# Two-layer S5, attention and delta-rule network with mixture of experts

A Trainium2 kernel in raw Bass, and a series of changes to it. Each change is traced through the code, then its result is given.

The kernel runs 256 tokens of width 1024 through two layers. Each layer projects the transposed activations `xT`, runs an S5 scan, a softmax attention branch and a chunked delta-rule branch, and normalises the result. Layer 0 then has a dense gated feed-forward block, and layer 1 has eight experts of which each token uses two, with a second pass if an expert has more than 128 tokens. The sync engine streams weight chunks into ring slots, the tensor engine writes the eight PSUM banks of `ps`, and the scalar and vector engines evacuate them. Explicit semaphores with running counts order the engines against each other, and `Order` objects make an engine wait for its own results.

## The inputs

The reference program's inputs, by name, type and shape:

~~~text
x: float32 [1, 256, 1024]
w_in: float32 [2, 1024, 2956]
w_out: float32 [2, 1024, 1024]
s5_lam_re: float32 [2, 16, 64]
s5_lam_im: float32 [2, 16, 64]
s5_log_dt: float32 [2, 16]
s5_b_re: float32 [2, 16, 64, 16]
s5_b_im: float32 [2, 16, 64, 16]
s5_c_re: float32 [2, 16, 16, 64]
s5_c_im: float32 [2, 16, 16, 64]
s5_d: float32 [2, 16, 16]
s5_glu_w: float32 [2, 256, 256]
s5_glu_b: float32 [2, 256]
gdn_conv_w: float32 [2, 4, 1152]
gdn_a_log: float32 [2, 6]
gdn_dt_bias: float32 [2, 6]
gdn_norm_w: float32 [2, 64]
ln1_g: float32 [2, 1024]
ln1_b: float32 [2, 1024]
ln2_g: float32 [2, 1024]
ln2_b: float32 [2, 1024]
ffn_w_gate: float32 [1, 1024, 3584]
ffn_w_up: float32 [1, 1024, 3584]
ffn_w_down: float32 [1, 3584, 1024]
moe_router: float32 [1, 1024, 8]
moe_w_gate: float32 [1, 8, 1024, 3584]
moe_w_up: float32 [1, 8, 1024, 3584]
moe_w_down: float32 [1, 8, 3584, 1024]
~~~

## The kernel

This version passes the check below. Parts that the changes do not touch are left out, as marked.

~~~python
from contextlib import ExitStack
import numpy as np
import concourse.bass as bass
from concourse import mybir
ALU = mybir.AluOpType
ACT = mybir.ActivationFunctionType
F32 = mybir.dt.float32
I32 = mybir.dt.int32
AX_X = mybir.AxisListType.X
P = 128
D = 1024
T = 256
L = 2
NB = T // P
KT = D // P
S5W, MBW, GDW = 256, 384, 384
HD = 64
NH = 6
CH = 64
NC = T // CH
ST = 8
FF = 3584
FC = FF // 512
NE = 8
ALPHA = float((2 * L) ** 0.25)
SCALE = HD ** -0.5
NEG = -1.0e30
C_U, C_Q, C_K, C_V = 0, 256, 640, 1024
C_G, C_Z = 1408, 2560
IN_COLS = 2956
ZAB = IN_COLS - C_Z
WIN = [(0, 512), (512, 512), (1024, 384), (1408, 512), (1920, 512), (2432, 524)]
SLOT = KT * 524
SLOTS = 4
NSLOT = 7
PER_LAYER = len(WIN) + 2
N_DENSE = 3 * FC
FIRST = [0, PER_LAYER + N_DENSE]
N_PRE = 2 * PER_LAYER + N_DENSE
EXP = 3 * FC
# ... lines 41 to 43 left out
CO = {n: 128 * i for i, n in enumerate(_names)}
C_REV = 128 * len(_names)
C_EPS6, C_EPS5, C_HPI, C_ONE = C_REV + 8, C_REV + 9, C_REV + 10, C_REV + 11
CW = C_REV + 12
# ... lines 48 to 52 left out
    def put(name, v):
        c[:, CO[name]:CO[name] + P] = v
# ... lines 55 to 70 left out
PO, PW = {}, 0
# ... lines 72 to 75 left out
ZS = (NSLOT - SLOTS) * SLOT
ZF = 9248
O_BP, O_CP, O_M, O_S = 0, 2304, 4352, 8448
O_PT = 0
O_DT, O_U, O_T, O_A, O_MM, O_LA = 0, 1536, 3072, 4608, 6144, 9216
O_SQ, O_RN, O_TG = 4608, 6144, 7680
O_SIG = 12032
O_QKV, O_Z = 0, 2304
O_UT, O_QKM, O_MV, O_CIN, O_Y, O_GW = 3072, 3584, 5120, 5888, 8224, 8736
O_KV, O_KG, O_KD, O_UP, O_WT, O_VP, O_O, O_ST = 3072, 4608, 5376, 6144, 6912, 7680, 8448, 3072
O_SG, O_H, O_HT, O_XG, O_P, O_PW, O_PWT, O_YE, O_FA = 0, 1024, 2048, 3072, 4096, 4352, 4608, 4864, 5888
def build(nc, x_in, w_in, w_out, consts, params, s5_b, glu_w, ln, wg, wu, wd, mg, mu, md, out):
    ctx = ExitStack()
    with ctx:
        def sb(name, cols, dt=F32):
            return ctx.enter_context(nc.sbuf_tensor(name, [P, cols], dt))
        sems = {}
        def sem(name):
            sems[name] = ctx.enter_context(nc.semaphore(name))
            return sems[name]
# ... lines 96 to 111 left out
        ps = ctx.enter_context(nc.psum_tensor("ps", [P, 8, 512], F32))
        def C(name, rows=slice(0, P)):
            return cst[rows, CO[name]:CO[name] + P]
        ident = C("ident")
        def slot(s):
            return ring[:, s * SLOT:(s + 1) * SLOT] if s < SLOTS else \
                zone_s[:, (s - SLOTS) * SLOT:(s - SLOTS + 1) * SLOT]
        def zs(o, n):
            return zone_s[:, o:o + n]
        def zf(o, n):
            return zone_f[:, o:o + n]
# ... lines 123 to 141 left out
        def by_pair(o):
            return zs(o, 1536).rearrange("p (i c) -> p i c", i=12)
        tg, dt_, U, Tm, A = by_pair(O_TG), by_pair(O_DT), by_pair(O_U), by_pair(O_T), by_pair(O_A)
        M = [by_pair(O_MM), by_pair(O_MM + 1536)]
        LA = zs(O_LA, 3072).rearrange("p (i w c) -> p i w c", i=12, w=2)
# ... lines 147 to 153 left out
        S = zf(O_ST, 384).rearrange("p (j e) -> p j e", j=3)
# ... lines 155 to 164 left out
        def sm(a, n):
            return small[:, a:a + n]
# ... lines 167 to 174 left out
        def by_bh(t):
            return t.rearrange("p (r j b) -> p b j r", r=2, j=3)
# ... lines 177 to 222 left out
        DENSE_UNITS = NB * FC
        class Order:
            def __init__(self, eng, s):
                self.eng, self.s, self.n = eng, s, 0
            def __call__(self, ins):
                ins.then_inc(self.s, 1)
                self.n += 1
            def wait(self):
                if self.n:
                    self.eng.wait_ge(self.s, self.n)
            def then(self, ins):
                self(ins)
                self.wait()
        def in_chunk(l, c):
            c0, n = WIN[c]
            return w_in[l].rearrange("(k p) n -> p k n", p=P)[:, :, c0:c0 + n], KT * n
        def wide(w, j):
            return w.rearrange("(k p) f -> p k f", p=P)[:, :, 512 * j:512 * (j + 1)]
        def tall(w, j):
            return w.rearrange("(k p) n -> p k n", p=P)[:, 4 * j:4 * (j + 1), :]
        def slot_wide(s, n=512):
            return slot(s)[:, 0:KT * n].rearrange("p (k n) -> p k n", k=KT)
        def slot_tall(s):
            return slot(s)[:, 0:4096].rearrange("p (k n) -> p k n", k=4)
        block = ctx.enter_context(nc.Block())
        @block.sync
        def _(sp):
            def wait_used(m):
                l = int(m >= FIRST[1])
                c = m - FIRST[l]
                if c < 6:
                    sp.wait_ge(proj_psum, 13 * l + (2, 4, 6, 8, 10, 13)[c])
                elif c == 6:
                    sp.wait_ge(wo_used, l + 1)
                elif c == 7:
                    sp.wait_ge(res_psum, 6 * l + 4)
                else:
                    j, w = divmod(c - PER_LAYER, 3)
                    sp.wait_ge((gate_psum, up_psum, down_done)[w], NB * (j + 1))
            def load(m, dst, src):
                if m >= SLOTS:
                    wait_used(m - SLOTS)
                sp.dma_start(dst, src).then_inc(slot_loaded[m % SLOTS], 16)
# ... lines 266 to 279 left out
            def expert_chunk(e, r):
                j, w = divmod(r, 3)
                src = (mg, mu, md)[w][0, bass.ds(e, 1)].rearrange("one a b -> (one a) b")
                dst = slot_wide(r % NSLOT) if w < 2 else slot_tall(r % NSLOT)
                sp.dma_start(dst, wide(src, j) if w < 2 else tall(src, j)).then_inc(slot_loaded[r % NSLOT], 16)
            for r in range(NSLOT):
                if r < SLOTS:
# ... lines 287 to 290 left out
            def wait_expert_used(i, r):
                j, w = divmod(r, 3)
                sp.wait_ge((gate_psum, up_psum, down_done)[w], i * FC + (DENSE_UNITS + j + 1))
            def stream(first):
                with sp.Fori(first, first + NE - 1) as i:
                    for r in range(NSLOT, EXP):
                        wait_expert_used(i, r - NSLOT)
                        expert_chunk(i - first, r)
                    for r in range(NSLOT):
                        wait_expert_used(i, r + EXP - NSLOT)
                        expert_chunk(i - (first - 1), r)
                for r in range(NSLOT, EXP):
                    wait_expert_used(first + NE - 1, r - NSLOT)
                    expert_chunk(NE - 1, r)
# ... lines 305 to 316 left out
        def phase_table(eng, step, l):
# ... lines 318 to 320 left out
            step(eng.memset(sin_t[:, :, 0:1], 0.0))
            step.wait()
            cur, nxt = (pr, pi), (qr, qi)
            k = 1
            tmp = zone_s[:, O_BP:O_BP + 2048] if l else zone_s[:, O_M:O_M + 2048]
            while k < T:
# ... lines 327 to 331 left out
                step(tt(b, sin_t[:, :, 0:k], sb_, ALU.mult))
                step.wait()
                step(tt(cos_t[:, :, k:2 * k], a, b, ALU.subtract))
                step.wait()
                step(tt(a, cos_t[:, :, 0:k], sb_, ALU.mult))
                step(tt(b, sin_t[:, :, 0:k], cb, ALU.mult))
                if 2 * k < T:
                    step(tt(t0, cur[0], cur[0], ALU.mult))
                    step(tt(t1, cur[1], cur[1], ALU.mult))
                    step(tt(nxt[1], cur[0], cur[1], ALU.mult))
                    step.wait()
                    step(tt(nxt[0], t0, t1, ALU.subtract))
                    step(eng.tensor_scalar(nxt[1], nxt[1], 2.0, None, ALU.mult))
                step.wait()
                last = tt(sin_t[:, :, k:2 * k], a, b, ALU.add)
                if 2 * k < T:
                    step(last)
                    step.wait()
                cur, nxt = nxt, cur
                k *= 2
# ... lines 352 to 383 left out
        def _(act):
            af = nc.scalar.activation
            step = Order(act, act_step)
            for l in range(L):
                n_x = 2 * l
                for q in range(2):
                    act.wait_ge(xt_psum, 4 * n_x + q + 1)
                    af(xT[:, 2 * q:2 * q + 2, :], ps[:, q, :], ACT.Copy).then_inc(xt_act, 1)
                if l == 0:
                    act.wait_ge(par_loaded, 16)
# ... lines 394 to 400 left out
                def evac(n, *pairs):
                    act.wait_ge(proj_psum, 13 * l + n + 1)
                    for k, (dst, src) in enumerate(pairs):
                        ins = af(dst, src, ACT.Copy)
                        if k == len(pairs) - 1:
                            ins.then_inc(proj_evac, 1)
                        else:
                            step(ins)
                if l:
# ... lines 410 to 426 left out
                for b, bank in ((0, 5), (1, 2)):
                    act.wait_ge(proj_psum, 13 * l + 12 + b)
                    step(af(ab[:, b, :], ps[:, bank, 384:396], ACT.Copy))
                    af(zt[:, b, :], ps[:, bank, 0:384], ACT.Silu).then_inc(proj_evac, 1)
                for c in range(3):
# ... lines 432 to 450 left out
                for h in range(NH):
                    act.wait_ge(pt_psum, NH * l + h + 1)
                    af(pT[:, h, :], ps[:, (7, 0)[h % 2], 0:384], ACT.Copy).then_inc(pt_evac, 1)
                act.wait_ge(gs_psum, l + 1)
                af(gsum, ps[:, 5, 0:48], ACT.Copy).then_inc(gs_evac, 1)
                act.wait_ge(gs_evac, l + 1)
                af(eg, gsum[:, 0:12], ACT.Exp).then_inc(gs_exp, 1)
# ... lines 458 to 467 left out
                for q, bank in enumerate((4, 5, 2)):
                    act.wait_ge(kv_psum, 3 * l + q + 1)
                    dst = zf(O_KV + 512 * q, 512)
                    af(dst, ps[:, bank, :], ACT.Copy).then_inc(kv_evac, 1)
                for n in range(15):
                    act.wait_ge(a_psum, 15 * l + n + 1)
                    g = n % 3
                    if n >= 3:
                        act.wait_ge(xy_psum, 15 * l + n - 2)
                    af(A[:, 4 * g:4 * g + 4, :], ps[:, (2, 5)[n % 2], :], ACT.Copy).then_inc(a_evac, 1)
                for q in range(2):
                    act.wait_ge(w_psum, 2 * l + q + 1)
                    af(wT[:, 2 * q:2 * q + 2 - q, :], ps[:, q, 0:512 - 256 * q], ACT.Copy).then_inc(w_evac, 1)
                for b in range(NB):
                    act.wait_ge(o_ready, NB * l + b + 1)
                    af(osq[:, b, :], o[:, b, :], ACT.Square).then_inc(o_sq, 1)
                    act.wait_ge(o_ss, NB * l + b + 1)
                    af(ss[:, 6 * b:6 * b + 6], ss[:, 6 * b:6 * b + 6], ACT.Sqrt, bias=cst[:, C_EPS6:C_EPS6 + 1],
                       scale=1.0 / HD).then_inc(o_std, 1)
                def norm(n):
                    for b in range(NB):
                        act.wait_ge(ln_var, NB * n + b + 1)
                        af(std[:, b:b + 1], mvar[:, 1:2], ACT.Sqrt, bias=cst[:, C_EPS5:C_EPS5 + 1])\
                            .then_inc(ln_std, 1)
                norm(2 * l)
                for q in range(2):
                    act.wait_ge(xt_psum, 4 * (n_x + 1) + q + 1)
                    af(xT[:, 2 * q:2 * q + 2, :], ps[:, (4, 3)[q], :], ACT.Copy).then_inc(xt_act, 1)
                if l == 0:
                    for u in range(DENSE_UNITS):
                        act.wait_ge(gate_psum, u + 1)
                        if u >= 2:
                            act.wait_ge(h_ready, u - 1)
                        af(sg[u % 2], ps[:, 4, :], ACT.Silu).then_inc(gate_silu, 1)
                        if u >= 1:
                            v = u - 1
                            act.wait_ge(ht_psum, v + 1)
                            if v >= 2:
                                act.wait_ge(down_done, v - 1)
                            af(hT[v % 2], ps[:, 6 + v % 2, :], ACT.Copy).then_inc(ht_evac, 1)
                    v = DENSE_UNITS - 1
                    act.wait_ge(ht_psum, v + 1)
                    act.wait_ge(down_done, v - 1)
                    af(hT[v % 2], ps[:, 6 + v % 2, :], ACT.Copy).then_inc(ht_evac, 1)
                    norm(1)
            act.wait_ge(gate_exp_in, 1)
            af(rt[:, 100:102], rt[:, 98:100], ACT.Exp).then_inc(gate_exp, 1)
            def gathered(n):
                act.wait_ge(xg_psum, n)
                af(xg[:, 0:4, :], ps[:, 2, :], ACT.Copy).then_inc(xg_act, 1)
            def expert(i):
                u0 = i * FC + DENSE_UNITS
                def evac_h(j):
                    act.wait_ge(ht_psum, u0 + (j + 1))
                    act.wait_ge(down_done, u0 + max(j - 1, 0))
                    af(hT[j % 2], ps[:, 6 + j % 2, :], ACT.Copy).then_inc(ht_evac, 1)
                for j in range(FC):
                    act.wait_ge(gate_psum, u0 + (j + 1))
                    act.wait_ge(h_ready, u0 + max(j - 1, 0))
                    af(sg[j % 2], ps[:, 4, :], ACT.Silu).then_inc(gate_silu, 1)
                    if j >= 1:
                        evac_h(j - 1)
                gathered(i * 2 + 3)
                evac_h(FC - 1)
                act.wait_ge(down_done, u0 + FC)
                af(ye[:, 0:512], ps[:, 0, :], ACT.Copy).then_inc(ye_act, 1)
            act.wait_ge(xt_psum, 16)
            gathered(1)
            with act.Fori(0, NE) as i:
                expert(i)
            act.wait_ge(route_ready, 1)
            most = act.value_load(count_i[0:1, 0:1], min_val=0, max_val=T)
            with act.If(most > P):
                with act.Fori(NE, 2 * NE) as i:
                    expert(i)
            for b in range(NB):
                act.wait_ge(ln_var, NB * 3 + b + 1)
                af(std[:, b:b + 1], mvar[:, 1:2], ACT.Sqrt, bias=cst[:, C_EPS5:C_EPS5 + 1]).then_inc(ln_std, 1)
        @block.vector
        def _(dve):
            v_ = nc.vector
            tt, ts, stt = v_.tensor_tensor, v_.tensor_scalar, v_.scalar_tensor_tensor
            step = Order(dve, dve_step)
            def pc(name, l, n):
                return par[:, PO[name] + l * n:PO[name] + (l + 1) * n]
            def s5_parameters():
                N = L * ST
# ... lines 555 to 561 left out
                big = 1.5 * 2.0 ** 23
                step.then(ts(k_, th, float(1 / (2 * np.pi)), big, ALU.mult, ALU.add))
                step.then(ts(k_, k_, -big, None, ALU.add))
                c1 = 6.28125
                c2 = float(np.float32(np.floor((2 * np.pi - c1) * 2 ** 20) / 2 ** 20))
                c3 = float(2 * np.pi - c1 - c2)
                for c in (c1, c2, c3):
                    step.then(stt(th, k_, -c, th, ALU.mult, ALU.add))
                step.then(ts(half, th, 0.5, float(np.float32(1.5707963)), ALU.mult, ALU.min))
                step.then(ts(half, half, -float(np.float32(1.5707963)), None, ALU.max))
                stt(ahalf, half, -1.0, half, ALU.mult, ALU.max).then_inc(s5_reduced, 1)
                step.then(ts(w, a, -100.0, 88.0, ALU.max, ALU.min))
                step.then(ts(w, w, 1.0 / 128, None, ALU.mult))
                fact = 3628800.0
                step.then(ts(e, w, 1.0 / fact, None, ALU.mult))
                for n in range(9, 0, -1):
                    fact = fact / (n + 1)
                    step.then(stt(e, e, 1.0 / fact, w, ALU.add, ALU.mult))
                for _i in range(7):
                    step.then(stt(e, e, 2.0, e, ALU.add, ALU.mult))
                step(ts(rad, e, 1.0, None, ALU.add))
                dve.wait_ge(s5_sines, 2)
                step.then(tt(t0, sh, sh, ALU.mult))
                step.then(ts(t0, t0, -2.0, None, ALU.mult))
                step(ts(pr, t0, 1.0, None, ALU.add))
                step.then(stt(pi, sh, 2.0, ch, ALU.mult, ALU.mult))
                step.then(tt(t1, e, pr, ALU.mult))
# ... lines 589 to 602 left out
                dve.wait_ge(s5_params, 1)
                ts(gbh[:, :], par[:, PO["gb"]:PO["gb"] + 4], 0.5, None, ALU.mult).then_inc(glu_bias, 1)
                dve.wait_ge(nA_exp, 1)
                step.then(ts(nA, nA, -1.0, None, ALU.mult))
            def c_padded(l):
                cc = par[:, PO["c"] + 256 * l:PO["c"] + 256 * (l + 1)].rearrange("p (j r f) -> p j r f", j=ST, r=2)
# ... lines 609 to 626 left out
                dve.wait_ge(c_ready, l + 1)
                step.wait()
            def s5_scan(l, t):
                re, im = ((6, 0), (4, 2))[t]
# ... lines 631 to 639 left out
                dve.wait_ge(bu_used, 2 * l + t + 1)
                step.wait()
                step(tt(mt[0], mt[0], mt[1], ALU.add))
                step.then(tt(mt[2], mt[2], mt[3], ALU.subtract))
                for jj in range(4):
                    r0 = 16 * 20 + 8 * l + 4 * t + jj
                    rad = s5s[:, r0:r0 + 1].to_broadcast([P, T])
                    for k in range(2):
                        step(v_.tensor_tensor_scan(mt[2 * k + 1][:, jj * T:(jj + 1) * T], rad,
                                                   mt[2 * k][:, jj * T:(jj + 1) * T], 0.0, ALU.mult, ALU.add))
                step.wait()
                step(tt(v3[0], v3[1], cs, ALU.mult))
                step(tt(v3[2], v3[3], sn, ALU.mult))
                step.wait()
                step(tt(out_s[0], v3[0], v3[2], ALU.subtract))
                step.wait()
                step(tt(v3[0], v3[3], cs, ALU.mult))
                step(tt(v3[2], v3[1], sn, ALU.mult))
                step.wait()
                tt(out_s[1], v3[0], v3[2], ALU.add).then_inc(states_ready, 1)
                dve.wait_ge(states_ready, 2 * l + t + 1)
            def norm(n, banks, sum_of):
                for b in range(NB):
                    dve.wait_ge(ln_loaded, 16 * (n + 1))
                    for c in range(2):
                        xc = x[:, b, 512 * c:512 * (c + 1)]
                        if banks is not None:
                            sum_of(b, c)
                            add = ps[:, banks[2 * b + c], :]
                        else:
                            add = fa[:, b, 512 * c:512 * (c + 1)]
                        step.then(stt(xc, xc, ALPHA, add, ALU.mult, ALU.add))
                        step(v_.bn_stats(stats[:, 6 * c:6 * c + 6], xc))
                    step.wait()
                    if b:
                        dve.wait_ge(ln_std, NB * n + b)
                    v_.bn_aggr(mvar, stats).then_inc(ln_var, 1)
                    dve.wait_ge(ln_var, NB * n + b + 1)
                    step.then(stt(x[:, b, :], x[:, b, :], mvar[:, 0:1], lnrow[:, 0, :], ALU.subtract, ALU.mult))
                    dve.wait_ge(ln_std, NB * n + b + 1)
                    step.then(v_.reciprocal(rstd, std[:, b:b + 1]))
                    s_done = out_ready if n == 3 else x_ready
                    stt(x[:, b, :], x[:, b, :], rstd, lnrow[:, 1, :], ALU.mult, ALU.add).then_inc(s_done, 1)
                    dve.wait_ge(s_done, (0 if n == 3 else NB * n) + b + 1)
            def x_transposed(n, banks):
                for q in range(2, 4):
                    dve.wait_ge(xt_psum, 4 * n + q + 1)
                    v_.tensor_copy(xT[:, 2 * q:2 * q + 2, :], ps[:, banks[q], :]).then_inc(xt_dve, 1)
            dve.wait_ge(cst_loaded, 16)
            dve.wait_ge(par_loaded, 16)
            for l in range(L):
# ... lines 691 to 707 left out
                dve.wait_ge(sc_evac, NH * (l + 1))
                step.wait()
                step(v_.tensor_reduce(nmax[:, 0:6], sc[:, :, 0:P], AX_X, ALU.max))
                step.then(v_.tensor_reduce(nmax[:, 6:12], sc[:, :, P:3 * P], AX_X, ALU.max))
                ts(nmax, nmax, -1.0, None, ALU.mult).then_inc(sc_max, 1)
                s5_scan(l, 1)
                dve.wait_ge(sc_exp, 2 * NH * (l + 1))
# ... lines 715 to 754 left out
                step.then(stt(sig, sig, 1.0, ys, ALU.add, ALU.mult))
                ts(xT[:, 0:2, :], sig, 0.5, None, ALU.mult).then_inc(mix_ready, 1)
                dve.wait_ge(pv_psum, l + 1)
                step(v_.tensor_copy(xT[:, 2:4, :], ps[:, 1, :]))
                v_.tensor_copy(xT[:, 4, :], ps[:, 4, 0:T]).then_inc(pv_evac, 1)
                dve.wait_ge(gs_evac, l + 1)
                step(ts(ngc, gsum[:, 0:12], -1.0, None, ALU.mult))
# ... lines 762 to 785 left out
                dve.wait_ge(gs_exp, 3 * (l + 1))
                step.wait()
                step.then(tt(ekl, ekl, beta, ALU.mult))
                for b in range(NB):
# ... lines 790 to 793 left out
                step(tt(zt.rearrange("p b (h d) -> p (b h) d", h=NH), zt.rearrange("p b (h d) -> p (b h) d", h=NH),
                        pc("nw", l, HD).unsqueeze(1).to_broadcast([P, 12, HD]), ALU.mult))
                step.wait()
                v_.memset(S, 0.0).then_inc(s_zero, 1)
                for v in range(5):
                    for g in range(3):
# ... lines 800 to 802 left out
                        if v < 4:
                            step(tt(Tm[:, i4, :], Tm[:, i4, :], ps[:, (0, 1, 3)[g], :]
                                    .rearrange("p (i c) -> p i c", i=4), ALU.subtract))
                        step.wait()
                        tt(U[:, i4, :], U[:, i4, :], ps[:, (4, 6, 7)[g], :].rearrange("p (i c) -> p i c", i=4),
                           ALU.subtract).then_inc(xy_used, 1)
# ... lines 809 to 811 left out
                for n in range(NC):
# ... lines 813 to 825 left out
                    dve.wait_ge(su_psum, NC * l + n + 1)
                    step.wait()
                    for r in range(2):
                        hr = slice(64 * r, 64 * r + 64)
# ... lines 830 to 846 left out
                for b in range(NB):
                    dve.wait_ge(ot_psum, NB * l + b + 1)
                    v_.tensor_copy(xT[:, 5:8, b * P:(b + 1) * P],
                                   ps[:, 3 + b, 0:384].rearrange("p (j t) -> p j t", j=3)).then_inc(mix_ready, 1)
                norm(2 * l, (0, 1, 2, 5), lambda b, c: dve.wait_ge(res_psum, 6 * l + 2 * b + c + 1))
# ... lines 852 to 861 left out
            def r8(a, n=16):
                return rt[:, a:a + n].rearrange("p (b e) -> p b e", b=2)
# ... lines 864 to 867 left out
            def b8(a):
                return a.unsqueeze(2).to_broadcast([P, 2, NE])
            dve.wait_ge(lg_psum, 1)
            step.then(v_.tensor_copy(lg, ps[:, 0, 0:16].rearrange("p (b e) -> p b e", b=2)))
            def first_max(src, m, one_hot):
                step.then(v_.tensor_reduce(m, src, AX_X, ALU.max))
                step.then(tt(t8, src, b8(m), ALU.is_equal))
                step.then(tt(t8, t8, rev, ALU.mult))
                step.then(v_.tensor_reduce(g1, t8, AX_X, ALU.max))
                step.then(tt(one_hot, rev, b8(g1), ALU.is_equal))
            first_max(lg, m1, oh1)
            step.then(stt(l2, oh1, NEG, lg, ALU.mult, ALU.add))
# ... lines 880 to 882 left out
            dve.wait_ge(gate_exp, 1)
            step.then(ts(g1, ex, 1.0, None, ALU.add))
            step.then(v_.reciprocal(g1, g1))
            step.then(tt(g2, ex, g1, ALU.mult))
            step(tt(oh1, oh1, b8(g1), ALU.mult))
            step.then(tt(oh2, oh2, b8(g2), ALU.mult))
            for e0 in (0, NE):
                step(tt(comb[:, :, e0:e0 + NE], oh1, oh2, ALU.add))
            step(v_.memset(comb[:, :, 16:17], 0.0))
            step(v_.memset(pos[:, :, 16:17], -1.0))
            dve.wait_ge(sel_ready, 1)
            dve.wait_ge(pos_psum, 1)
            step.then(stt(t8, ps[:, 1, 0:16].rearrange("p (b e) -> p b e", b=2), 1000.0, sel_, ALU.add, ALU.mult))
            step(ts(pos[:, :, 0:NE], t8, -1000.0, None, ALU.add))
            step(ts(pos[:, :, NE:2 * NE], t8, -1000.0 - P, None, ALU.add))
            step.then(v_.tensor_reduce(m1[:, 0:1], ps[:, 1, 16:24], AX_X, ALU.max))
            v_.tensor_copy(count_i[:, 0:1], m1[:, 0:1]).then_inc(route_ready, 1)
            for b in range(NB):
                ts(pick[:, b, :], C("iota"), pos[:, b, 0:1], None, ALU.is_equal).then_inc(pick_ready, 1)
            v_.memset(fa, 0.0).then_inc(sc_added, 1)
            dve.wait_ge(sc_added, 1)
            def gathered(n):
                dve.wait_ge(xg_psum, n)
                v_.tensor_copy(xg[:, 4:8, :], ps[:, 3, :]).then_inc(xg_dve, 1)
            gathered(2)
            def expert(i):
                u0 = i * FC + DENSE_UNITS
                for b in range(NB):
                    ts(pickw[:, b, :], C("iota"), pos[:, b, bass.ds(i, 1)], comb[:, b, bass.ds(i, 1)],
                       ALU.is_equal, ALU.mult).then_inc(pickw_ready, 1)
                dve.wait_ge(xg_psum, i * 2 + 2)
                for b in range(NB):
                    ts(pick[:, b, :], C("iota"), pos[:, b, bass.ds(i + 1, 1)], None, ALU.is_equal)\
                        .then_inc(pick_ready, 1)
                dve.wait_ge(pwt_psum, i + 1)
                v_.tensor_copy(pwT, ps[:, 7, 0:T]).then_inc(pwt_evac, 1)
                for j in range(FC):
                    dve.wait_ge(gate_silu, u0 + (j + 1))
                    dve.wait_ge(up_psum, u0 + (j + 1))
                    dve.wait_ge(ht_psum, u0 + max(j - 1, 0))
                    tt(hh[j % 2], ps[:, 5, :], sg[j % 2], ALU.mult).then_inc(h_ready, 1)
                dve.wait_ge(down_done, u0 + FC)
                v_.tensor_copy(ye[:, 512:1024], ps[:, 1, :]).then_inc(ye_dve, 1)
                gathered(i * 2 + 4)
                for k, bank in enumerate((7, 6, 2, 3)):
                    b, c = divmod(k, 2)
                    dve.wait_ge(sc_out, i * 4 + (k + 1))
                    f = fa[:, b, 512 * c:512 * (c + 1)]
                    tt(f, f, ps[:, bank, :], ALU.add).then_inc(sc_added, 1)
                dve.wait_ge(sc_added, i * 4 + 5)
            with dve.Fori(0, NE) as i:
                expert(i)
            most = dve.value_load(count_i[0:1, 0:1], min_val=0, max_val=T)
            with dve.If(most > P):
                with dve.Fori(NE, 2 * NE) as i:
                    expert(i)
            norm(3, None, None)
        @block.tensor
        def _(pe):
            mm, tr = nc.tensor.matmul, nc.tensor.transpose
            def chunk(m):
                pe.wait_ge(slot_loaded[m % SLOTS], 16 * (m // SLOTS + 1))
            def transpose_x(n, banks):
                for b in range(NB):
                    if n:
                        pe.wait_ge(x_ready, NB * (n - 1) + b + 1)
                    for k in range(KT):
                        c0 = (k % 2) * T + b * P
                        ins = tr(ps[:, banks[k // 2], c0:c0 + P], x[:, b, k * P:(k + 1) * P], ident)
                        if b and k % 2:
                            ins.then_inc(xt_psum, 1)
                pe.wait_ge(xt_act, 2 * (n + 1))
                pe.wait_ge(xt_dve, 2 * (n + 1))
            def features(bank, col, w, c0, last=None):
                for k in range(KT):
                    ins = mm(ps[:, bank, col:col + T], w[:, k, c0:c0 + P], xT[:, k, :], start=(k == 0),
                             stop=(k == KT - 1))
                return ins
            def tokens(bank, n, w, c0, b):
                for k in range(KT):
                    ins = mm(ps[:, bank, 0:n], xT[:, k, b * P:(b + 1) * P], w[:, k, c0:c0 + n], start=(k == 0),
                             stop=(k == KT - 1))
                return ins
            pe.wait_ge(cst_loaded, 16)
            pe.wait_ge(x_loaded, 32)
            for l in range(L):
                m0 = FIRST[l]
                transpose_x(2 * l, (0, 1, 6, 7))
                w = [slot_wide((m0 + c) % SLOTS, WIN[c][1]) for c in range(len(WIN))]
                chunk(m0)
                features(4, 0, w[0], 0)
                features(4, T, w[0], P).then_inc(proj_psum, 1)
                features(5, 0, w[0], 2 * P)
                features(5, T, w[0], 3 * P).then_inc(proj_psum, 1)
                chunk(m0 + 1)
                features(2, 0, w[1], 0)
                features(2, T, w[1], P).then_inc(proj_psum, 1)
                features(3, 0, w[1], 2 * P)
                features(3, T, w[1], 3 * P).then_inc(proj_psum, 1)
                def s5_in(t):
                    re, im = ((6, 0), (4, 2))[t]
                    for r, bank in ((0, re), (1, im)):
                        for jj in range(4):
                            ins = mm(ps[:, bank + jj // 2, (jj % 2) * T:(jj % 2 + 1) * T], b_pad[:, 4 * t + jj, r, :],
                                     uT[:, t, :], start=True, stop=True)
                    ins.then_inc(bu_psum, 1)
# ... lines 989 to 1147 left out
                def project(k, bank_at, first, final):
                    b, c = divmod(bank_at, 2)
                    return mm(ps[:, (0, 1, 2, 5)[bank_at], :], xT[:, k, b * P:(b + 1) * P],
                              wo[k // 4][:, k % 4, 512 * c:512 * (c + 1)], start=first, stop=final)
                for n in range(NC):
# ... lines 1153 to 1200 left out
                if l == 0:
                    def hidden_T(u):
                        pe.wait_ge(h_ready, u + 1)
                        if u >= 2:
                            pe.wait_ge(ht_evac, u - 1)
                        for q in range(4):
                            ins = tr(ps[:, 6 + u % 2, q * P:(q + 1) * P], hh[u % 2][:, q * P:(q + 1) * P], ident)
                        ins.then_inc(ht_psum, 1)
# ... lines 1209 to 1221 left out
                    for u in range(DENSE_UNITS):
                        j, b = divmod(u, NB)
                        m = PER_LAYER + 3 * j
                        for w_, bank, s_psum in ((0, 4, gate_psum), (1, 5, up_psum)):
# ... lines 1226 to 1229 left out
                            for k in range(KT):
                                ins = mm(ps[:, bank, :], xT[:, k, b * P:(b + 1) * P], wv[:, k, :],
                                         start=(k == 0), stop=(k == KT - 1))
                            ins.then_inc(s_psum, 1)
# ... lines 1234 to 1240 left out
            for b in range(NB):
                for k in range(KT):
                    ins = mm(ps[:, 0, NE * b:NE * (b + 1)], xT[:, k, b * P:(b + 1) * P], rw[:, k, :],
                             start=(k == 0), stop=(k == KT - 1))
            ins.then_inc(lg_psum, 1)
# ... lines 1246 to 1252 left out
            def gather(half):
                for k in range(4 * half, 4 * half + 4):
                    for b in range(NB):
                        ins = mm(ps[:, 2 + half, (k % 4) * P:(k % 4 + 1) * P], x[:, b, k * P:(k + 1) * P],
                                 pick[:, b, :], start=(b == 0), stop=(b == NB - 1))
                ins.then_inc(xg_psum, 1)
            pe.wait_ge(pick_ready, 2)
            gather(0)
            gather(1)
            pre = [len([m for m in range(N_PRE) if m % SLOTS == s]) if s < SLOTS else 0 for s in range(NSLOT)]
            def expert(i):
                u0 = i * FC + DENSE_UNITS
                def loaded(r):
                    s = r % NSLOT
                    pe.wait_ge(slot_loaded[s], i * (16 * EXP // NSLOT) + 16 * (pre[s] + r // NSLOT + 1))
                def hidden_T(j):
                    pe.wait_ge(h_ready, u0 + (j + 1))
                    pe.wait_ge(ht_evac, u0 + max(j - 1, 0))
                    for q in range(4):
                        ins = tr(ps[:, 6 + j % 2, q * P:(q + 1) * P], hh[j % 2][:, q * P:(q + 1) * P], ident)
                    ins.then_inc(ht_psum, 1)
                def down(j):
                    r = 3 * j + 2
                    loaded(r)
                    pe.wait_ge(ht_evac, u0 + (j + 1))
                    for c in range(2):
                        for q in range(4):
                            ins = mm(ps[:, c, :], hT[j % 2][:, q, :], slot_tall(r % NSLOT)[:, q, 512 * c:512 * (c + 1)],
                                     start=(j == 0 and q == 0), stop=(j == FC - 1 and q == 3))
                    ins.then_inc(down_done, 1)
                for j in range(FC):
                    for w_, bank, s_psum in ((0, 4, gate_psum), (1, 5, up_psum)):
                        r = 3 * j + w_
                        loaded(r)
                        pe.wait_ge((gate_silu, h_ready)[w_], u0 + j)
                        if j == 0 and w_ == 0:
                            pe.wait_ge(xg_act, i + 1)
                            pe.wait_ge(xg_dve, i + 1)
                        wv = slot_wide(r % NSLOT)
                        for k in range(KT):
                            ins = mm(ps[:, bank, :], xg[:, k, :], wv[:, k, :], start=(k == 0), stop=(k == KT - 1))
                        ins.then_inc(s_psum, 1)
                        if not (j or w_):
                            pe.wait_ge(pickw_ready, i * 2 + 2)
                            pe.wait_ge(sc_added, i * 4 + 1)
                            for b in range(NB):
                                t_ = tr(ps[:, 7, b * P:(b + 1) * P], pickw[:, b, :], ident)
                            t_.then_inc(pwt_psum, 1)
                        if j and w_ == 0:
                            if j == 2:
                                pe.wait_ge(pwt_evac, i + 1)
                            hidden_T(j - 1)
                    if j:
                        down(j - 1)
                pe.wait_ge(pick_ready, i * 2 + 4)
                gather(0)
                hidden_T(FC - 1)
                down(FC - 1)
                gather(1)
                pe.wait_ge(ye_act, i + 1)
                pe.wait_ge(ye_dve, i + 1)
                pe.wait_ge(pwt_evac, i + 1)
                pe.wait_ge(ht_evac, u0 + FC)
                for k, bank in enumerate((7, 6, 2, 3)):
                    if k == 2:
                        pe.wait_ge(xg_act, i + 2)
                        pe.wait_ge(xg_dve, i + 2)
                    b, c = divmod(k, 2)
                    mm(ps[:, bank, :], pwT[:, b * P:(b + 1) * P], ye[:, 512 * c:512 * (c + 1)], start=True,
                       stop=True).then_inc(sc_out, 1)
            with pe.Fori(0, NE) as i:
                expert(i)
# ... lines 1325 to 1329 left out
def tiles(a):
    return np.moveaxis(a.reshape(*a.shape[:-1], a.shape[-1] // P, P), -1, 0)
def kernel(x, w_in, w_out, s5_lam_re, s5_lam_im, s5_log_dt, s5_b_re, s5_b_im, s5_c_re, s5_c_im, s5_d, s5_glu_w,
# ... lines 1333 to 1340 left out
    G, N, Q = 16, 64, 16
# ... lines 1342 to 1352 left out
    for name, v in (("lre", by_state(s5_lam_re)), ("lim", by_state(s5_lam_im)),
                    ("ldt", by_state(np.broadcast_to(np.asarray(s5_log_dt)[:, :, None], (L, G, N)))),
                    ("d", tiles(np.asarray(s5_d).reshape(L, S5W)).reshape(P, -1)),
                    ("gb", tiles(np.asarray(s5_glu_b)).reshape(P, -1)),
# ... lines 1357 to 1370 left out
    for name in order:
        a = np.ascontiguousarray(arr[name])
        sent[f"in_{name}"] = a
        args.append(nc.dram_tensor(f"in_{name}", a.shape, mybir.dt.from_np(a.dtype), kind="ExternalInput").ap())
    out = nc.dram_tensor("out_0", (1, T, D), F32, kind="ExternalOutput").ap()
# ... lines 1376 to 1379 left out
~~~

## The check

Each version is built for the chip and then run in the instruction-level simulator with its race detector on. The run must end, and the outputs must be finite and agree with the reference within bounds. A version can fail by a data race (a PSUM bank conflict among them), a semaphore race, a deadlock, NaN or inf, wrong values, a read of memory that it has not written, or a refusal by the build. The simulator fills memory that was never written with NaN and refuses most reads of bytes that still belong to an earlier tile.

## Change 1, to the kernel above

~~~diff
--- before.py
+++ after.py
@@ -530,6 +530,7 @@
                 gathered(i * 2 + 3)
                 evac_h(FC - 1)
                 act.wait_ge(down_done, u0 + FC)
+                act.wait_ge(sc_out, i * 4)
                 af(ye[:, 0:512], ps[:, 0, :], ACT.Copy).then_inc(ye_act, 1)
             act.wait_ge(xt_psum, 16)
             gathered(1)
@@ -898,15 +899,18 @@
             step.then(v_.tensor_reduce(m1[:, 0:1], ps[:, 1, 16:24], AX_X, ALU.max))
             v_.tensor_copy(count_i[:, 0:1], m1[:, 0:1]).then_inc(route_ready, 1)
             for b in range(NB):
-                ts(pick[:, b, :], C("iota"), pos[:, b, 0:1], None, ALU.is_equal).then_inc(pick_ready, 1)
-            v_.memset(fa, 0.0).then_inc(sc_added, 1)
-            dve.wait_ge(sc_added, 1)
+                step(ts(pick[:, b, :], C("iota"), pos[:, b, 0:1], None, ALU.is_equal)) if b == 0 else \
+                    ts(pick[:, b, :], C("iota"), pos[:, b, 0:1], None, ALU.is_equal).then_inc(pick_ready, 1)
+            step.wait()
+            v_.memset(fa, 0.0).then_inc(pick_ready, 1)
+            dve.wait_ge(pick_ready, 2)
             def gathered(n):
                 dve.wait_ge(xg_psum, n)
                 v_.tensor_copy(xg[:, 4:8, :], ps[:, 3, :]).then_inc(xg_dve, 1)
             gathered(2)
             def expert(i):
                 u0 = i * FC + DENSE_UNITS
+                dve.wait_ge(pwt_psum, i)
                 for b in range(NB):
                     ts(pickw[:, b, :], C("iota"), pos[:, b, bass.ds(i, 1)], comb[:, b, bass.ds(i, 1)],
                        ALU.is_equal, ALU.mult).then_inc(pickw_ready, 1)
@@ -929,7 +933,7 @@
                     dve.wait_ge(sc_out, i * 4 + (k + 1))
                     f = fa[:, b, 512 * c:512 * (c + 1)]
                     tt(f, f, ps[:, bank, :], ALU.add).then_inc(sc_added, 1)
-                dve.wait_ge(sc_added, i * 4 + 5)
+                dve.wait_ge(sc_added, i * 4 + 4)
             with dve.Fori(0, NE) as i:
                 expert(i)
             most = dve.value_load(count_i[0:1, 0:1], min_val=0, max_val=T)
@@ -1275,6 +1279,9 @@
                     r = 3 * j + 2
                     loaded(r)
                     pe.wait_ge(ht_evac, u0 + (j + 1))
+                    if j == 0:
+                        pe.wait_ge(ye_act, i)
+                        pe.wait_ge(ye_dve, i)
                     for c in range(2):
                         for q in range(4):
                             ins = mm(ps[:, c, :], hT[j % 2][:, q, :], slot_tall(r % NSLOT)[:, q, 512 * c:512 * (c + 1)],
@@ -1294,7 +1301,7 @@
                         ins.then_inc(s_psum, 1)
                         if not (j or w_):
                             pe.wait_ge(pickw_ready, i * 2 + 2)
-                            pe.wait_ge(sc_added, i * 4 + 1)
+                            pe.wait_ge(sc_added, i * 4)
                             for b in range(NB):
                                 t_ = tr(ps[:, 7, b * P:(b + 1) * P], pickw[:, b, :], ident)
                             t_.then_inc(pwt_psum, 1)
~~~

The change drops the `sc_added` increment of the `fa` memset and lowers its waits by one, lets that memset give one of the two `pick_ready` increments, and adds waits on `sc_out`, `pwt_psum`, `ye_act` and `ye_dve`. Two things are to be checked: whether `pick_ready` at 2 implies both halves of `pick` are written, and whether every `sc_added` wait matches four increments per expert.

`pick[:, 0, :]` is now written under `step(...)`, which raises `dve_step`, and the write of `pick[:, 1, :]` raises `pick_ready`. `step.wait()` then holds the vector engine until `dve_step` has its count, and only after it comes `v_.memset(fa, 0.0).then_inc(pick_ready, 1)`. The memset's increment therefore implies half 0, the other increment is half 1's own, and `pe.wait_ge(pick_ready, 2)` covers both. Each expert adds two more, which meets `i * 2 + 4`.

`sc_added` is now raised only by the additions over banks 7, 6, 2 and 3, four per expert. After expert i it is 4i + 4, the vector engine's wait. The tensor engine's `i * 4` is the total of experts 0 to i - 1. At i = 0 it asks nothing, but `pickw_ready` at 2 comes from writes issued after `dve.wait_ge(pick_ready, 2)`, so the memset has finished.

The added waits ask for `sc_out` at 4i and `pwt_psum`, `ye_act` and `ye_dve` at i. Experts before i produce all of these, so no circle forms.

Verdict: it passes the check.

Result: the version passed the check.

## Change 2, on top of change 1

~~~diff
--- before.py
+++ after.py
@@ -933,7 +933,7 @@
                     dve.wait_ge(sc_out, i * 4 + (k + 1))
                     f = fa[:, b, 512 * c:512 * (c + 1)]
                     tt(f, f, ps[:, bank, :], ALU.add).then_inc(sc_added, 1)
-                dve.wait_ge(sc_added, i * 4 + 4)
+                dve.wait_ge(sc_added, i * 4 + 5)
             with dve.Fori(0, NE) as i:
                 expert(i)
             most = dve.value_load(count_i[0:1, 0:1], min_val=0, max_val=T)
~~~

The change raises the vector engine's `sc_added` wait at the end of each `expert(i)` from `i * 4 + 4` to `i * 4 + 5`. Two things are to be checked: whether the increments of `sc_added` issued by that point can reach `i * 4 + 5`, and whether all four additions into `fa` have completed before the next expert or `norm(3, None, None)` touches `fa`.

In the version it starts from, `v_.memset(fa, 0.0)` raises `pick_ready`, and `sc_added` rises only through `tt(f, f, ps[:, bank, :], ALU.add).then_inc(sc_added, 1)`. That line runs for four banks in each expert. When the vector engine reaches the wait of expert 0, four additions have been issued, so the count can reach 4, while `i * 4 + 5` asks for 5.

The fifth increment would be the first addition of expert 1, which stands behind this wait in the vector engine's own stream. The engine therefore waits for itself. The tensor engine goes on to expert 1 and runs its first gate matmuls, then needs `pickw_ready` at 4. It has 2, because the writes of `pickw` for expert 1 are also behind the vector engine's wait. The sync engine then waits for an `up_psum` count that the tensor engine does not deliver.

As for `fa`, a count of 4 already means that all four additions have completed, so the extra unit protects nothing. The kernel deadlocks at the end of expert 0.

Verdict: it deadlocks.

Result: the version deadlocked.

~~~text
DeadlockException: Deadlock detected!
simulate(): machine quiescent with 5 timeline(s) still parked — deadlock:
  Core 0: DVE waits for an instruction of its own.
  The program has branches, so an instruction said to be still to come may never run.
  Core 0: DVE is stuck at I-2647 (RegisterAlu, just before kernel.py:939): scatter_added (Sem222) is 4 and must be >= 5. DVE I-2631 (TensorTensor, kernel.py:935) adds 1 on each pass of its loop, and DVE is stuck in that loop at I-2647; 7 more instructions would add to it.
  Core 0: PE is stuck at I-4851 (RegisterAlu, just before kernel.py:1306): pickw_ready (Sem213) is 2 and must be >= 4. DVE I-2539 (TensorScalarPtr, kernel.py:915) adds 1 on each pass of its loop, and DVE is stuck in that loop at I-2647; 3 more instructions would add to it.
[cut]
~~~

## Change 3, on top of change 1

~~~diff
--- before.py
+++ after.py
@@ -971,7 +971,7 @@
             pe.wait_ge(x_loaded, 32)
             for l in range(L):
                 m0 = FIRST[l]
-                transpose_x(2 * l, (0, 1, 6, 7))
+                transpose_x(2 * l, (0, 1, 2, 3))
                 w = [slot_wide((m0 + c) % SLOTS, WIN[c][1]) for c in range(len(WIN))]
                 chunk(m0)
                 features(4, 0, w[0], 0)
~~~

The change makes the first `transpose_x` of each layer write PSUM banks 2 and 3 where it wrote banks 6 and 7. Two things are to be checked: whether the `x_transposed` copies into `xT[:, 4:8, :]` read the same banks that `transpose_x` fills, and whether all earlier accesses to banks 2 and 3 have finished when layer 1's transposes write them.

`transpose_x` writes block k to `ps[:, banks[k // 2], c0:c0 + P]`, so blocks 4 to 7 now go to banks 2 and 3. The version it starts from passes the check with those blocks in banks 6 and 7, so its `x_transposed` copies into `xT[:, 4:8, :]` must read banks 6 and 7. The diff leaves the copies alone.

In layer 0 the transposes are the tensor engine's first work. The increment after k = 5 of token block 1 brings `xt_psum` to 3, which satisfies `dve.wait_ge(xt_psum, 4 * n + q + 1)` for q = 2. The vector engine then reads bank 6. The tensor engine cannot have filled it by other work, because it stops at `pe.wait_ge(xt_dve, 2 * (n + 1))` until both copies are done. The copy reads PSUM that was never written.

Earlier accesses to banks 2 and 3 matter only in layer 1, and layer 0 fails first. The Trainium skill's page on PSUM says that within a process nothing resets its data between kernels, so after another kernel a chip would copy leftovers into `xT`.

Verdict: it reads memory that it has not written, or goes out of bounds.

Result: the version read memory that it had not written, or went out of bounds.

~~~text
RuntimeError: Attempt to read data for psum tensor ps (id: 1) accessed memory that's uninitialized
~~~

## Change 4, on top of change 1

~~~diff
--- before.py
+++ after.py
@@ -1301,7 +1301,7 @@
                         ins.then_inc(s_psum, 1)
                         if not (j or w_):
                             pe.wait_ge(pickw_ready, i * 2 + 2)
-                            pe.wait_ge(sc_added, i * 4)
+                            pe.wait_ge(sc_added, i * 4 + 1)
                             for b in range(NB):
                                 t_ = tr(ps[:, 7, b * P:(b + 1) * P], pickw[:, b, :], ident)
                             t_.then_inc(pwt_psum, 1)
~~~

The change raises the tensor engine's `sc_added` wait before the `pickw` transposes of each `expert(i)` from `i * 4` to `i * 4 + 1`. Two things are to be checked: whether `sc_added` can reach `i * 4 + 1` without work that the tensor engine issues after this wait, and whether bank 7's previous reader has finished before those transposes overwrite it.

`sc_added` rises only at `tt(f, f, ps[:, bank, :], ALU.add).then_inc(sc_added, 1)`, four times per expert, since the `fa` memset raises `pick_ready` in the version it starts from. At i = 0 the tensor engine runs the first gate matmuls, passes `pickw_ready` at 2 and then asks for `sc_added` at 1. The count is 0.

The first addition belongs to the end of the vector engine's `expert(0)`. Before it that engine must pass `dve.wait_ge(pwt_psum, i + 1)`, which asks for 1. `t_.then_inc(pwt_psum, 1)` sits on the transposes directly behind the tensor engine's new wait. So the tensor engine waits for an addition, the addition is behind `pwt_psum`, and `pwt_psum` is behind the tensor engine's wait. Neither can move.

Bank 7's last reader in the preceding expert is the k = 0 addition, and a count of `i * 4` already includes all four additions of expert i - 1. The extra unit can come only from expert i itself, and the kernel deadlocks in expert 0.

Verdict: it deadlocks.

Result: the version deadlocked.

~~~text
DeadlockException: Deadlock detected!
simulate(): machine quiescent with 10 timeline(s) still parked — deadlock:
  Core 0: PE waits for DVE, DVE waits for PE.
  The program has branches, so an instruction said to be still to come may never run.
  Core 0: PE is stuck at I-4851 (Matmult, kernel.py:1306): scatter_added (Sem222) is 0 and must be >= 1. DVE I-2631 (TensorTensor, kernel.py:935) would add 1, but comes 27 instructions after I-2575, where DVE is stuck; 7 more instructions would add to it.
  Core 0: DVE is stuck at I-2575 (TensorCopy, kernel.py:922): pwt_psum (Sem214) is 0 and must be >= 1. PE I-4852 (Matmult, kernel.py:1306) would add 1, but comes 1 instruction after I-4851, where PE is stuck; 1 more instruction would add to it.
[cut]
~~~

## Change 5, to the kernel above

~~~diff
--- before.py
+++ after.py
@@ -492,7 +492,7 @@
                 norm(2 * l)
                 for q in range(2):
                     act.wait_ge(xt_psum, 4 * (n_x + 1) + q + 1)
-                    af(xT[:, 2 * q:2 * q + 2, :], ps[:, (4, 3)[q], :], ACT.Copy).then_inc(xt_act, 1)
+                    af(xT[:, 2 * q:2 * q + 2, :], ps[:, 4 + q, :], ACT.Copy).then_inc(xt_act, 1)
                 if l == 0:
                     for u in range(DENSE_UNITS):
                         act.wait_ge(gate_psum, u + 1)
~~~

The change makes the scalar engine's second copy into `xT` after `norm(2 * l)` read PSUM bank 5 where it read bank 3. Two things are to be checked: whether the second `transpose_x` of each layer puts the blocks for `xT[:, 2:4, :]` in bank 5, and whether the copy's read of bank 5 is ordered against every other engine's access to that bank.

`transpose_x` places blocks k = 2 and 3 in `banks[1]`, and the copy with q = 1 moves that bank to `xT[:, 2:4, :]`. The kernel above passes the check while this copy reads `(4, 3)[1]`, bank 3, so its second `transpose_x` puts the two blocks in bank 3. The diff does not touch the transposes. Bank 5 is one of the banks `(0, 1, 2, 5)` that `project` fills and `norm(2 * l, (0, 1, 2, 5), ...)` adds to `x`, and it does not hold blocks 2 and 3.

The read is ordered. `xt_psum` rises only on token block 1, whose transposes wait for that block's `x_ready`, and this follows the vector engine's read of bank 5. In `transpose_x` token block 0 waits only for its own `x_ready`, which comes before the vector engine reads bank 5 for block 1, so in a kernel that passes the banks of this call do not include bank 5. The next gate and up matmuls come after `pe.wait_ge(xt_act, 2 * (n + 1))`. So nothing stops the copy, and it reads data that has been written.

`xT[:, 2:4, :]` thus receives foreign numbers. The dense gate and up products of layer 0 and the router's logits contract `xT[:, k, ...]` over all eight k, two of them false, so the output is wrong.

Verdict: it gives wrong values.

Result: the version gave wrong values.

~~~text
output 0 (1, 256, 1024): relative error 7.648e-01 (under 2e-2 is asked for); farthest at (0, 187, 991): 3.093688726425171 for -7.944572448730469
~~~
